# A change to a kernel

A Trainium2 kernel in Tile. Each change is traced through the code before it is run; then its result is given, and at the end why.

## The reference

~~~python
import jax, jax.numpy as jnp
from jax import lax
import numpy as np
D_MODEL = 1024
BATCH = 1
SEQ = 512
DEPTH = 1
CHUNK = 64
D_RNN = 1280
RNN_HEADS = 20
RNN_HEAD_DIM = D_RNN // RNN_HEADS
CONV_WIDTH = 4
LRU_C = 8.0
D_SGU = 1024
SGU_GROUPS = 8
SGU_GROUP_DIM = D_SGU // SGU_GROUPS
SGU_BLOCK = 128
N_BRANCH = 2
D_FF = 4 * D_MODEL
D_IN = 2 * D_RNN + 2 * D_SGU + N_BRANCH * D_MODEL
EPS = 1e-6
kernel_name = "hybrid_rglru_sgu_gated_encoder"
def rmsnorm(x, g):
    xf = x.astype(jnp.float32)
    y = xf * lax.rsqrt(jnp.mean(xf * xf, axis=-1, keepdims=True) + EPS)
    return (y * g.astype(jnp.float32)).astype(x.dtype)
def layernorm(x, g, b):
    xf = x.astype(jnp.float32)
    mu = jnp.mean(xf, axis=-1, keepdims=True)
    xc = xf - mu
    y = xc * lax.rsqrt(jnp.mean(xc * xc, axis=-1, keepdims=True) + EPS)
    return (y * g.astype(jnp.float32) + b.astype(jnp.float32)).astype(x.dtype)
def causal_depthwise_conv(x, w, b):
    s = x.shape[1]
    xp = jnp.pad(x, ((0, 0), (CONV_WIDTH - 1, 0), (0, 0)))
    y = b
    for k in range(CONV_WIDTH):
        y = y + xp[:, k:k + s, :] * w[k]
    return y
def rg_lru(x, w_a, b_a, w_x, b_x, lam):
    bsz, s, _ = x.shape
    xh = x.reshape(bsz, s, RNN_HEADS, RNN_HEAD_DIM)
    r = jax.nn.sigmoid(jnp.einsum('bshi,hij->bshj', xh, w_a) + b_a).reshape(bsz, s, D_RNN)
    i = jax.nn.sigmoid(jnp.einsum('bshi,hij->bshj', xh, w_x) + b_x).reshape(bsz, s, D_RNN)
    log_a = (-LRU_C * r.astype(jnp.float32)) * jax.nn.softplus(-lam.astype(jnp.float32))
    a = jnp.exp(log_a)
    norm = jnp.sqrt(-jnp.expm1(2.0 * log_a))
    u = norm * (i * x).astype(jnp.float32)
    def combine(left, right):
        a_l, b_l = left
        a_r, b_r = right
        return a_l * a_r, a_r * b_l + b_r
    _, h = lax.associative_scan(combine, (a, u), axis=1)
    return h.astype(x.dtype)
def spatial_gating(u, v, w_s, b_s, ln_g, ln_b):
    bsz, s, _ = u.shape
    nblk = s // SGU_BLOCK
    v = layernorm(v, ln_g, ln_b)
    vb = v.reshape(bsz, nblk, SGU_BLOCK, SGU_GROUPS, SGU_GROUP_DIM)
    chunk_id = jnp.arange(SGU_BLOCK) // CHUNK
    mask = (chunk_id[:, None] >= chunk_id[None, :]).astype(w_s.dtype)
    mixed = jnp.einsum('gts,bnsgc->bntgc', w_s * mask, vb)
    mixed = mixed + jnp.transpose(b_s)[None, None, :, :, None]
    return u * mixed.reshape(bsz, s, D_SGU)
def hybrid_layer(x, norm_mix_g, w_in, conv_w, conv_b, lru_w_a, lru_b_a, lru_w_x, lru_b_x,
                 lru_lambda, sgu_ln_g, sgu_ln_b, sgu_w_s, sgu_b_s, w_branch_a, w_branch_b,
                 w_out, norm_ffn_g, w_up, w_down):
    h = rmsnorm(x, norm_mix_g)
    proj = jnp.einsum('bsd,de->bse', h, w_in)
    cuts = np.cumsum([D_RNN, D_RNN, D_SGU, D_SGU, D_MODEL])
    x_rnn, g_rnn, u, v, gate_a, gate_b = jnp.split(proj, cuts, axis=-1)
    xr = causal_depthwise_conv(x_rnn, conv_w, conv_b)
    ya = rg_lru(xr, lru_w_a, lru_b_a, lru_w_x, lru_b_x, lru_lambda) * jax.nn.gelu(g_rnn)
    ya = jnp.einsum('bsr,rd->bsd', ya, w_branch_a)
    yb = spatial_gating(jax.nn.gelu(u), jax.nn.gelu(v), sgu_w_s, sgu_b_s, sgu_ln_g, sgu_ln_b)
    yb = jnp.einsum('bsc,cd->bsd', yb, w_branch_b)
    merged = jax.nn.sigmoid(gate_a) * ya + jax.nn.sigmoid(gate_b) * yb
    x = x + jnp.einsum('bsd,de->bse', merged, w_out)
    h2 = rmsnorm(x, norm_ffn_g)
    f = jnp.square(jax.nn.relu(jnp.einsum('bsd,df->bsf', h2, w_up)))
    return x + jnp.einsum('bsf,fd->bsd', f, w_down)
def setup_inputs(seed: int = 0) -> dict:
    key = jax.random.key(seed)
    ks = jax.random.split(key, 24)
    f32 = jnp.float32
    def nrm(k, shape, scale):
        return jax.random.normal(k, shape, f32) * scale
    a_c = jax.random.uniform(ks[7], (DEPTH, D_RNN), f32, 0.9, 0.999)
    a0 = a_c ** (1.0 / LRU_C)
    lru_lambda = jnp.log(a0) - jnp.log1p(-a0)
    return {
        "x": nrm(ks[0], (BATCH, SEQ, D_MODEL), 1.0),
        "norm_mix_g": 1.0 + nrm(ks[1], (DEPTH, D_MODEL), 0.02),
        "w_in": nrm(ks[2], (DEPTH, D_MODEL, D_IN), D_MODEL ** -0.5),
        "conv_w": nrm(ks[3], (DEPTH, CONV_WIDTH, D_RNN), CONV_WIDTH ** -0.5),
        "conv_b": nrm(ks[4], (DEPTH, D_RNN), 0.02),
        "lru_w_a": nrm(ks[5], (DEPTH, RNN_HEADS, RNN_HEAD_DIM, RNN_HEAD_DIM), RNN_HEAD_DIM ** -0.5),
        "lru_b_a": nrm(ks[6], (DEPTH, RNN_HEADS, RNN_HEAD_DIM), 0.02),
        "lru_w_x": nrm(ks[8], (DEPTH, RNN_HEADS, RNN_HEAD_DIM, RNN_HEAD_DIM), RNN_HEAD_DIM ** -0.5),
        "lru_b_x": nrm(ks[9], (DEPTH, RNN_HEADS, RNN_HEAD_DIM), 0.02),
        "lru_lambda": lru_lambda,
        "sgu_ln_g": 1.0 + nrm(ks[10], (DEPTH, D_SGU), 0.02),
        "sgu_ln_b": nrm(ks[11], (DEPTH, D_SGU), 0.02),
        "sgu_w_s": nrm(ks[12], (DEPTH, SGU_GROUPS, SGU_BLOCK, SGU_BLOCK), SGU_BLOCK ** -0.5),
        "sgu_b_s": 1.0 + nrm(ks[13], (DEPTH, SGU_GROUPS, SGU_BLOCK), 0.02),
        "w_branch_a": nrm(ks[14], (DEPTH, D_RNN, D_MODEL), D_RNN ** -0.5),
        "w_branch_b": nrm(ks[15], (DEPTH, D_SGU, D_MODEL), D_SGU ** -0.5),
        "w_out": nrm(ks[16], (DEPTH, D_MODEL, D_MODEL), D_MODEL ** -0.5),
        "norm_ffn_g": 1.0 + nrm(ks[17], (DEPTH, D_MODEL), 0.02),
        "w_up": nrm(ks[18], (DEPTH, D_MODEL, D_FF), D_MODEL ** -0.5),
        "w_down": nrm(ks[19], (DEPTH, D_FF, D_MODEL), D_FF ** -0.5),
        "final_norm_g": 1.0 + nrm(ks[20], (D_MODEL,), 0.02),
    }
def reference(x, norm_mix_g, w_in, conv_w, conv_b, lru_w_a, lru_b_a, lru_w_x, lru_b_x,
              lru_lambda, sgu_ln_g, sgu_ln_b, sgu_w_s, sgu_b_s, w_branch_a, w_branch_b,
              w_out, norm_ffn_g, w_up, w_down, final_norm_g):
    for l in range(DEPTH):
        x = hybrid_layer(x, norm_mix_g[l], w_in[l], conv_w[l], conv_b[l], lru_w_a[l], lru_b_a[l],
                         lru_w_x[l], lru_b_x[l], lru_lambda[l], sgu_ln_g[l], sgu_ln_b[l],
                         sgu_w_s[l], sgu_b_s[l], w_branch_a[l], w_branch_b[l], w_out[l],
                         norm_ffn_g[l], w_up[l], w_down[l])
    return rmsnorm(x, final_norm_g)
_first_inputs = setup_inputs
def setup_inputs(seed=0):
    import zlib
    import numpy as np
    out = dict(_first_inputs(seed))
    spreads = {}
    factors = {'norm_mix_g': 3.885,
     'lru_b_a': 60.502,
     'lru_b_x': 51.103,
     'sgu_ln_g': 36.175,
     'sgu_ln_b': 33.39,
     'sgu_b_s': 29.128,
     'norm_ffn_g': 14.147,
     'final_norm_g': 8.813,
     'conv_b': 7.129}
    for name, (base, spread) in spreads.items():
        noise = np.random.default_rng([zlib.crc32(name.encode()), seed]).standard_normal(out[name].shape)
        drawn = base * np.exp(spread * noise) if base else spread * noise
        out[name] = __import__('jax').numpy.asarray(drawn.astype(out[name].dtype))
    for name, factor in factors.items():
        out[name] = (out[name] * factor).astype(out[name].dtype)
    return out
_narrow_inputs = setup_inputs
def setup_inputs(seed=0):
    out = dict(_narrow_inputs(seed))
    wider = {'conv_b': 3.97,
     'lru_b_a': 4.02,
     'lru_b_x': 4.13,
     'sgu_ln_g': 4.03,
     'sgu_ln_b': 4.03,
     'sgu_b_s': 4.01,
     'final_norm_g': 3.35}
    for name, times in wider.items():
        mean = out[name].mean()
        out[name] = (mean + times * (out[name] - mean)).astype(out[name].dtype)
    return out
_drawn_inputs = setup_inputs
def setup_inputs(seed=0):
    import zlib
    import numpy as np
    out = dict(_drawn_inputs(seed))
    spreads = {}
    factors = {}
    for name, (base, spread) in spreads.items():
        noise = np.random.default_rng([zlib.crc32(name.encode()), seed]).standard_normal(out[name].shape)
        drawn = base * np.exp(spread * noise) if base else spread * noise
        out[name] = __import__('jax').numpy.asarray(drawn.astype(out[name].dtype))
    for name, factor in factors.items():
        out[name] = (out[name] * factor).astype(out[name].dtype)
    return out
~~~

## The kernel

This version passes the check below. Parts that the changes do not touch are left out, as marked.

~~~python
from contextlib import ExitStack
import numpy as np
import concourse.bass as bass
import concourse.tile as tile
from concourse import mybir
from concourse.masks import make_identity
from concourse._compat import with_exitstack
F32 = mybir.dt.float32
F32R = mybir.dt.float32r
AF = mybir.ActivationFunctionType
ALU = mybir.AluOpType
P = 128
T = 512
D = 1024
KT = D // P
R = 1280
RT = R // P
NB = T // P
G = 8
FF = 4096
NCH = 4
FT = FF // NCH // P
# ... lines 23 to 28 stand in the diff
)
ORDER = [(s[:-1], int(s[-1])) for s in ORDER.split()]
C_GMIX = 0
C_GFFN = C_GMIX + KT
C_CW = C_GFFN + KT
C_CB = C_CW + 4 * RT
C_BA = C_CB + RT
C_BX = C_BA + RT
C_LAM = C_BX + RT
C_BS = C_LAM + RT
NPAR = C_BS + G
PRODUCTS = ("p1", "p2", "p5", "p6", "p3", "p7", "p4")
HK = KT // 2
HT = T // 2
# ... lines 43 to 70 stand in the diff
    pad = padp.tile([P, 424], F32, name="pad")
    nc.gpsimd.memset(pad[:, 0:8], 0.0)
    x_stack, t_stack = ExitStack(), ExitStack()
    xp = x_stack.enter_context(tc.tile_pool(name="xp", bufs=24, side="right", reuse_waits="tile"))
    tp = t_stack.enter_context(tc.tile_pool(name="tp", bufs=51, reuse_waits="tile"))
    def t2(name, dt=F32, shape=None):
        return tp.tile(shape or [P, T], dt, tag="t2", name=name)
    def tx(name, dt=F32):
        return xp.tile([P, T], dt, tag="tx", name=name)
    def psum(name):
        return ps.tile([P, T], F32, tag="ps", name=name)
    par_sb = const.tile([P, NPAR], F32, name="par_sb")
    def pc(i):
        return par_sb[:, i : i + 1]
    nc.scalar.dma_start(out=par_sb, in_=par)
    ones = const.tile([P, P], F32, name="ones")
    nc.vector.memset(ones, 1.0 / D)
    warm = psum("warm")
    for _ in range(WARM):
        nc.tensor.matmul(warm[:, 0:P], ones, ones, start=True, stop=True)
    eps_t = const.tile([P, 1], F32, name="eps_t")
    nc.vector.memset(eps_t, EPS)
    first_table = const.tile([P, 1], F32, name="first_table")
    nc.scalar.activation(first_table, eps_t, AF.Sqrt)
    def split(src, hi, lo, scale=None):
        if scale is None:
            nc.scalar.activation(hi, src, AF.Copy)
            nc.vector.tensor_tensor(out=lo, in0=src, in1=hi.bitcast(F32), op=ALU.subtract)
        else:
            nc.scalar.activation(hi, src, AF.Copy, scale=scale)
            nc.vector.scalar_tensor_tensor(
                out=lo, in0=src, scalar=scale, in1=hi.bitcast(F32), op0=ALU.mult, op1=ALU.subtract
            )
    def parts(name, src, scale=None, shape=None, new=None):
        if new is None:
            hi, lo = t2(f"{name}h", F32R, shape), t2(f"{name}l", F32R, shape)
        else:
            hi, lo = new(f"{name}h", F32R), new(f"{name}l", F32R)
        split(src, hi, lo, scale)
        return hi, lo
    now = [0]
    due = {}
    mp = [None]
    def later(n, fn):
        due.setdefault(now[0] + n, []).append(fn)
    def tick():
# ... lines 117 to 173 stand in the diff
            nc.gpsimd.dma_start(out=lo, in_=src, accum_op=ALU.add)
        else:
            w = UB * P // pieces
            for i in range(pieces):
                sl = slice(i * w, (i + 1) * w)
                split(src[:, sl], hi[:, sl], lo[:, sl])
        ready[n] = (hi, lo)
    prep = [None]
    def ahead_of(n, whole):
        if prep[0] is not None:
            prep[0](n, whole)
    def item():
        n = pos[0]
# ... lines 187 to 199 stand in the diff
    def blocks(n=1):
        if block[0] == UB:
            block[:] = [0, item()]
        sl = slice(block[0] * P, (block[0] + n) * P)
        block[0] += n
        return block[1][0][:, sl], block[1][1][:, sl]
    def mm3(acc, lhs, rhs, start, stop):
        nc.tensor.matmul(acc, lhs[0], rhs[0], start=start, stop=False)
        nc.tensor.matmul(acc, lhs[0], rhs[1], start=False, stop=False)
        nc.tensor.matmul(acc, lhs[1], rhs[0], start=False, stop=stop)
    def col_tile(name, mov):
        acc = psum(name)
# ... lines 212 to 215 left out
    xts = [t2(f"xt{k}") for k in range(KT)]
    def load_x(k):
        nc.sync.dma_start(out=xts[k], in_=xT[k])
# ... lines 219 to 226 left out
    for k in range(5, KT):
        load_x(k)
    xg = [None] * KT
    ssq = t2("ssq")
# ... lines 231 to 242 left out
    r_tok = const.tile([P, NB], F32, name="r_tok")
# ... lines 244 to 251 left out
        nc.tensor.matmul(ms_b, ones, ssq, start=True, stop=True)
# ... lines 253 to 255 left out
        nc.scalar.activation(r_b, ms_b, AF.Sqrt, bias=eps_t)
# ... lines 257 to 259 left out
        acc = [psum(f"{name}{h}_{b}") for b in range(NB)]
# ... lines 261 to 273 left out
    def first(k):
# ... lines 275 to 287 left out
    rstd = const.tile([P, NB], F32, name="rstd")
# ... lines 289 to 292 left out
    def v_stats():
        for b in range(NB):
            nc.vector.bn_aggr(out=mv[:, b, :], in_=stats[:, b, :, :].rearrange("p a c -> p (a c)"))
        nc.scalar.activation(rstd, mv[:, :, 1], AF.Sqrt, bias=eps_t)
        nc.vector.reciprocal(rstd, rstd)
    def u_out(h, acc):
        for b in range(NB):
            nc.scalar.activation(u_t[b][h], acc[b], AF.Gelu_apprx_tanh, scale=r_tok[:, b : b + 1])
# ... lines 301 to 303 left out
    ident = const.tile([P, P], F32, name="ident")
    def side_loads():
        for i in range(2):
            for h in range(2):
                t = ln_sb[i][h] = t2(f"ln{i}_{h}")
                nc.scalar.dma_start(out=t, in_=ln[i : i + 1, h * T : (h + 1) * T].partition_broadcast(P))
        make_identity(nc, ident)
    def ws_in(i):
        raw = t2(f"wsr{i}")
        nc.scalar.dma_start(out=raw, in_=wsT[:, i * T : (i + 1) * T])
        nc.gpsimd.memset(raw.rearrange("p (g t) -> p g t", t=P)[64:128, :, 0:64], 0.0)
        later(1, lambda: ws.append(parts(f"ws{i}", raw)))
    def lw_in(i):
        raw = t2(f"lwr{i}")
        nc.scalar.dma_start(out=raw, in_=lruw[:, i * T : (i + 1) * T])
        later(1, lambda: lw.append(parts(f"lw{i}", raw)))
    def lru_block(j, n):
        s = (j % 2) * 2 + n
        return tuple(a[:, s * P : (s + 1) * P] for a in lw[j // 2])
    sp = const.tile([P, RT], F32, name="sp")
    ea = const.tile([P, RT], F32, name="ea")
    q = const.tile([P, RT], F32, name="q")
    q2 = const.tile([P, RT], F32, name="q2")
# ... lines 327 to 333 stand in the diff
        nc.vector.tensor_scalar(out=q, in0=ea, scalar1=2.0, scalar2=None, op0=ALU.add)
        nc.vector.reciprocal(q, q)
        nc.vector.tensor_tensor(out=q, in0=q, in1=ea, op=ALU.mult)
        nc.vector.tensor_tensor(out=q2, in0=q, in1=q, op=ALU.mult)
        nc.vector.memset(sp, 1.0 / 17.0)
        for n in range(15, 0, -2):
            nc.vector.tensor_tensor(out=sp, in0=sp, in1=q2, op=ALU.mult)
            nc.vector.tensor_scalar(out=sp, in0=sp, scalar1=1.0 / n, scalar2=None, op0=ALU.add)
        nc.vector.tensor_tensor(out=sp, in0=sp, in1=q, op=ALU.mult)
        nc.vector.tensor_scalar(out=q, in0=lam, scalar1=-1.0, scalar2=0.0, op0=ALU.mult, op1=ALU.max)
        nc.vector.scalar_tensor_tensor(out=sp, in0=sp, scalar=2.0, in1=q, op0=ALU.mult, op1=ALU.add)
        nc.vector.tensor_scalar(out=cneg, in0=sp, scalar1=-8.0, scalar2=None, op0=ALU.mult)
        nc.vector.tensor_scalar(out=cpos, in0=sp, scalar1=8.0, scalar2=None, op0=ALU.mult)
    vn = {}
    def norm_v(g):
        h, c0 = divmod(g * P, T)
        t = t2(f"vn{g}", F32, [P, NB, P])
        for b in range(NB):
            nc.vector.tensor_scalar(
                out=t[:, b, :], in0=v_t[b][h][:, c0 : c0 + P], scalar1=mv[:, b, 0:1], scalar2=rstd[:, b : b + 1],
                op0=ALU.subtract, op1=ALU.mult,
            )
        gl, bl = (ln_sb[i][h][:, c0 : c0 + P].unsqueeze(1).broadcast_to([P, NB, P]) for i in range(2))
        nc.vector.tensor_tensor(out=t, in0=t, in1=gl, op=ALU.mult)
        nc.vector.tensor_tensor(out=t, in0=t, in1=bl, op=ALU.add)
        vn[g] = parts(f"vn{g}", t, None, [P, NB, P])
    yb = [None] * G
    def mix(g):
        h, c0 = divmod(g * P, T)
        wg = tuple(a[:, (g % 4) * P : (g % 4 + 1) * P] for a in ws[g // 4])
        acc = psum(f"mix{g}")
        mm3(acc, wg, vn.pop(g), True, True)
        ybt = t2(f"ybt{g}", F32, [P, NB, P])
        for b in range(NB):
            nc.vector.scalar_tensor_tensor(
                out=ybt[:, b, :], in0=acc[:, b * P : (b + 1) * P], scalar=pc(C_BS + g),
                in1=u_t[b][h][:, c0 : c0 + P], op0=ALU.add, op1=ALU.mult,
            )
        def turn():
            tr = psum(f"ybT{g}")
            for b in range(NB):
# ... lines 375 to 380 stand in the diff
    later(2, decay)
    later(3, lambda: ws_in(0))
    acc = tok_half("v", 1)
    v_out(1, acc)
    v_stats()
    for g in range(G):
        later(1 + g - g // 4, lambda g=g: norm_v(g))
    later(1, lambda: ws_in(1))
    later(5, lambda: lw_in(0))
    acc = tok_half("u", 0)
    u_out(0, acc)
    acc = tok_half("u", 1)
    u_out(1, acc)
    for g in range(G):
        later(1 + g, lambda g=g: mix(g))
    h_t, ya = [None] * RT, [None] * RT
    def x_out(j, acc):
        xrp = tp.tile([P, T + 4], F32, tag="xrp", name=f"xrp{j}", bufs=2)
        nc.gpsimd.memset(xrp[:, 0:4], 0.0)
        nc.vector.tensor_tensor(out=xrp[:, 4:], in0=acc, in1=r_b, op=ALU.mult)
        xr = t2(f"xr{j}")
        nc.vector.tensor_scalar(
            out=xr, in0=xrp[:, 1 : 1 + T], scalar1=pc(C_CW + j), scalar2=pc(C_CB + j), op0=ALU.mult, op1=ALU.add
        )
        for k in range(1, 4):
            nc.vector.scalar_tensor_tensor(
                out=xr, in0=xrp[:, 1 + k : 1 + k + T], scalar=pc(C_CW + k * RT + j), in1=xr, op0=ALU.mult, op1=ALU.add
            )
        ya_, yb_ = t2(f"xra{j}", F32R), t2(f"xrb{j}", F32R)
        lo_h, hi_h = slice(0, 64), slice(64, P)
        nc.scalar.activation(ya_[lo_h], xr[lo_h], AF.Copy)
# ... lines 412 to 414 left out
        xs = (ya_, yb_)
# ... lines 416 to 419 left out
        acc = [psum(f"gate{j}_{n}") for n in range(2)]
# ... lines 421 to 426 left out
        for dst, n, src, o, c in (
            (rg, 0, lo_h, lo_h, C_BA), (rg, 1, hi_h, hi_h, C_BA), (ig, 0, hi_h, lo_h, C_BX), (ig, 1, lo_h, hi_h, C_BX)
        ):
            nc.scalar.activation(dst[o], acc[n][src], AF.Sigmoid, bias=par_sb[o, c + j : c + j + 1])
        a, s, w = t2(f"a{j}"), t2(f"s{j}"), t2(f"w{j}")
        nc.scalar.activation(a, rg, AF.Exp, scale=cneg[:, j : j + 1])
        nc.scalar.activation(s, rg, AF.Tanh, scale=cpos[:, j : j + 1])
# ... lines 434 to 444 left out
    def g_out(j, acc):
# ... lines 446 to 448 left out
        def prod():
            nc.vector.tensor_tensor(out=gr, in0=gr, in1=h_t[j], op=ALU.mult)
            ya[j] = parts(f"ya{j}", gr)
        later(5, prod)
    sig = {}
    mg = [None] * KT
    def gate_out(kind, j, acc):
        gs = sig[kind, j] = t2(f"{kind}s{j}")
        nc.vector.tensor_tensor(out=gs, in0=acc, in1=r_b, op=ALU.mult)
        nc.scalar.activation(gs, gs, AF.Sigmoid)
    def branch_b_out(j, acc):
        gs = sig["gb", j]
        nc.vector.tensor_tensor(out=gs, in0=acc, in1=gs, op=ALU.mult)
    def branch_a_out(j, acc):
        gs = sig["ga", j]
        nc.vector.tensor_tensor(out=gs, in0=acc, in1=gs, op=ALU.mult)
        nc.vector.tensor_tensor(out=gs, in0=gs, in1=sig["gb", j], op=ALU.add)
        mg[j] = parts(f"mg{j}", gs)
    for kind, j in ORDER:
        acc = col_tile(f"{kind}{j}", {"bb": yb, "ba": ya}.get(kind, xg))
        if kind == "x":
            x_out(j, acc)
        elif kind == "g":
            g_out(j, acc)
        elif kind == "bb":
            branch_b_out(j, acc)
        elif kind == "ba":
            branch_a_out(j, acc)
        else:
# ... lines 478 to 495 stand in the diff
            sq = t2(f"sqb{j}")
# ... lines 497 to 568 stand in the diff
            src = a_[c][f"a{th + 1}{kh + 1}"]
            hi = mp[0].tile([P, HK, HT], F32R, tag="fhfl"[2 * kh : 2 * kh + 2], name=f"fw{kh}{th}", bufs=2)
            lo = los[:, th]
            split(src, hi, lo)
            whole_f[kh, th] = (hi, lo)
# ... lines 574 to 582 stand in the diff
        first = q in ("p1", "p2", "p5")
        if first:
            bank[k] = [(pd if k == "d" else pe).tile([P, T], F32, tag=k, name=f"{q}{c}_{j}") for j in range(2)]
        w = [item(), None]
        fh, fl = fac[c, q]
        def mm(j, h):
            for kk in range(2 * h, 2 * h + 2):
                lhs = tuple(x[:, kk, j * P : (j + 1) * P] for x in (fh, fl))
                rhs = tuple(x[:, (kk - 2 * h) * T : (kk - 2 * h + 1) * T] for x in w[h])
                for n, (li, ri) in enumerate(((0, 0), (0, 1), (1, 0))):
                    nc.tensor.matmul(
                        bank[k][j], lhs[li], rhs[ri], start=first and kk == 0 and n == 0,
                        stop=kk == HK - 1 and n == 2, skip_group_check=True,
                    )
        mm(0, 0)
        mm(1, 0)
        w[1] = item()
        mm(0, 1)
        mm(1, 1)
        th, nh = {"p1": (0, 0), "p2": (0, 0), "p5": (1, 1), "p6": (0, 1), "p3": (0, 1), "p7": (1, 1), "p4": (1, 0)}[q]
# ... lines 603 to 614 stand in the diff
        def mm(b, half, k, w):
            fh, fl = (x[:, 2 * half + k, b % 2 * P : (b % 2 + 1) * P] for x in whole_f[kh, b // 2])
            wh, wl = (x[:, k * T : (k + 1) * T] for x in w)
            for n, (l, r) in enumerate(((fh, wh), (fh, wl), (fl, wh))):
                nc.tensor.matmul(
                    bank[b], l, r, start=kh == 0 and half == 0 and k == 0 and n == 0, stop=kh == 1 and half == 1 and k == 1 and n == 2
                )
        if kh == 0 or nh == 0 and not end:
            for k in range(2):
                for b in range(NB):
                    mm(b, half, k, w)
        if not end:
            return
        for b in range(NB):
            for i in range(1 - nh, 2):
                for k in range(2):
# ... lines 631 to 637 stand in the diff
                    finish(b)
    gfin, og = [None], [None, None]
    s3 = const.tile([P, NB, 2], F32, name="s3")
    r3 = const.tile([P, NB], F32, name="r3")
    def square(b, h):
        if h == 0 and b % 2 == 0:
            og[b // 2] = mp[0].tile([P, 2, 2, T], F32, tag="fa", name=f"o{b // 2}", bufs=4)
        x = xk[b][h]
        nc.scalar.activation(og[b // 2][:, b % 2, h], x, AF.Square, accum_out=s3[:, b, h : h + 1])
        nc.vector.tensor_tensor(out=x, in0=x, in1=gfin[0][:, h * T : (h + 1) * T], op=ALU.mult)
    def finish(b):
        r = r3[:, b : b + 1]
        nc.vector.tensor_tensor(out=r, in0=s3[:, b, 0:1], in1=s3[:, b, 1:2], op=ALU.add)
        nc.scalar.activation(r, r, AF.Sqrt, bias=eps_t, scale=1.0 / D)
        nc.vector.reciprocal(r, r)
        for h in range(2):
            o = og[b // 2][:, b % 2, h]
            nc.vector.tensor_scalar(out=o, in0=xk[b][h], scalar1=r, scalar2=None, op0=ALU.mult)
            (nc.sync, nc.scalar)[h].dma_start(out=out[b * P : (b + 1) * P, h * T : (h + 1) * T], in_=o)
# ... lines 657 to 672 stand in the diff
            down(*step[1:])
    assert pos[0] == len(items) and block[0] == UB
def _blocks(w, cols):
    k = w.shape[0] // P
    return [w[i * P : (i + 1) * P, c : c + P] for c in cols for i in range(k)]
def _layout(i):
    w_in, w_a, w_b, w_o, w_up, w_dn = (
        np.asarray(i[n])[0] for n in ("w_in", "w_branch_a", "w_branch_b", "w_out", "w_up", "w_down")
    )
    o_g, o_u, o_v, o_ga, o_gb = R, 2 * R, 2 * R + D, 2 * R + 2 * D, 2 * R + 3 * D
    bl = []
    for o in (o_v, o_u):
        for h in range(2):
            for k in range(KT):
                bl += [w_in[k * P : (k + 1) * P, o + h * T + c * P : o + h * T + (c + 1) * P] for c in range(4)]
    srcs = {"x": (w_in, 0), "g": (w_in, o_g), "ga": (w_in, o_ga), "gb": (w_in, o_gb), "bb": (w_b, 0), "ba": (w_a, 0)}
    for kind, j in ORDER:
# ... lines 690 to 697 stand in the diff
    for n, name in enumerate(("lru_w_a", "lru_w_x")):
        w = np.asarray(i[name])[0]
        for j in range(RT):
            for s in (slice(0, 64), slice(64, P)):
                lruw[s, 2 * j, n * 64 : n * 64 + 64] = w[2 * j]
                lruw[s, 2 * j + 1, 64 - n * 64 : P - n * 64] = w[2 * j + 1]
    def cols(a):
        return np.asarray(a).reshape(-1, P).T
    par = np.concatenate(
        [
            cols(i["norm_mix_g"]), cols(i["norm_ffn_g"]), cols(i["conv_w"]),
            cols(i["conv_b"]), cols(i["lru_b_a"]), cols(i["lru_b_x"]), cols(i["lru_lambda"]), cols(i["sgu_b_s"]),
        ],
        axis=1,
    )
# ... lines 713 to 718 stand in the diff
        "par": par,
        "ln": np.concatenate([np.asarray(i["sgu_ln_g"]), np.asarray(i["sgu_ln_b"]), np.asarray(i["final_norm_g"])[None]], axis=0),
    }
def kernel(**inputs):
    import concourse.bacc as bacc
    from concourse.bass_utils import run_bass_kernel_spmd
    nc = bacc.Bacc("TRN2", target_bir_lowering=False, num_devices=1)
    arrays, args = {}, []
    for name, a in _layout(inputs).items():
        a = np.ascontiguousarray(a)
        arrays[f"in_{name}"] = a
        args.append(nc.dram_tensor(f"in_{name}", a.shape, mybir.dt.from_np(a.dtype), kind="ExternalInput").ap())
    args.append(nc.dram_tensor("out_y", (T, D), F32, kind="ExternalOutput").ap())
    with tile.TileContext(nc, schedule_with_timeline_sim=True) as tc:
        trunk(tc, *args)
    r = run_bass_kernel_spmd(nc, [arrays], core_ids=[0])
    return np.asarray(r.results[0]["out_y"])[None]
~~~

## The check

Each version is built for the chip and then run in the instruction-level simulator with its race detector on. The run must end, and the outputs must be finite and agree with the reference within bounds. A version can fail by a data race, a semaphore race, a deadlock, NaN or inf, wrong values, a read of memory that it has not written, or a refusal by the build. The simulator fills memory that was never written with NaN and refuses most reads of bytes that still belong to an earlier tile. Tile gives a tile its slot at its first write; tiles of one tag take their slots in the order in which the code first writes them, while other ready work may be reordered; a deadlock over slots is found when the kernel is built. The race detector takes semaphore waits and drains, with what follows from them, as order. Queue order serves between TensorE's matmuls and transposes, except in the row-tile case below; on another engine it does not order a compute instruction's write after an earlier compute instruction's read, whatever the distance. It also counts as data races, when nothing orders them, two engines on one PSUM bank and 32-partition quadrant, reads included; two matmuls from different row tiles of one tiling mode into one bank and quadrant; and two Pool instructions in which different Q7 cores both read or both write the same 16 partitions, the cores being counted from each operand's start partition. A wait on an engine's compute instruction covers its earlier compute instructions. Most reads of SBUF or PSUM bytes last written under another tensor's name are refused, padding included.

## Change 1, to the kernel above

~~~diff
--- before.py
+++ after.py
@@ -23,6 +23,7 @@
 EPS = 1e-6
 UB = 8
 WARM = 10
+NRAW = 3
 ORDER = (
     "gb0 x0 gb1 g0 gb2 x1 gb3 g1 gb4 x2 bb0 g2 bb1 x3 gb5 g3 bb2 x4 gb6 g4 bb3 x5 gb7 g5 bb4 x6 ga0 g6 "
     "bb5 x7 ga1 g7 bb6 x8 ga2 g8 bb7 x9 ga3 g9 ga4 ga5 ga6 ga7 ba0 ba1 ba2 ba3 ba4 ba5 ba6 ba7"
@@ -43,28 +44,21 @@
 AHEAD = 120
 def mlp_steps():
     steps = [("up", 0, j) for j in range(FT)]
-    for c in range(NCH):
-        more = [("up", c + 1, j) for j in range(FT)] if c + 1 < NCH else []
-        if c + 1 == NCH:
-            steps += [("whole", c, kh, nh, half) for nh in range(2) for kh in range(2) for half in range(2)]
-            break
-        order = PRODUCTS
-        for q in order:
-            if c + 2 == NCH and q == "p4":
-                steps += more
-                more = []
-            steps.append(("dn", c, q))
-            n = 2 if c + 2 == NCH and q == "p3" else 1
-            steps += more[:n]
-            more = more[n:]
-        steps += more
+    for c in range(NCH - 2):
+        for q in PRODUCTS:
+            steps += [("dn", c, q), ("pr", c + 1, q)]
+    c = NCH - 2
+    for s in "d1 u1 u2 d2 u5 u6 d5 u3 d6 u7 d3 u4 d7 d4".split():
+        steps.append(("dn", c, f"p{s[1]}") if s[0] == "d" else ("pr", c + 1, f"p{s[1]}"))
+    steps += [("whole", c + 1, kh, nh, half) for nh in range(2) for kh in range(2) for half in range(2)]
     return steps
 @with_exitstack
-def trunk(ctx: ExitStack, tc: tile.TileContext, xT, wall, wdn, lruw, wsT, par, ln, out):
+def trunk(ctx: ExitStack, tc: tile.TileContext, xT, wall, wup, wdn, lruw, wsT, par, ln, out):
     nc = tc.nc
     n_units = wall.shape[0]
     const = ctx.enter_context(tc.tile_pool(name="const", bufs=1))
-    wp = ctx.enter_context(tc.tile_pool(name="wp", bufs=3))
+    wp = ctx.enter_context(tc.tile_pool(name="wp", bufs=1))
+    dp = ctx.enter_context(tc.tile_pool(name="dp", bufs=1, space=bass.MemoryType.DRAM))
     ps_stack = ExitStack()
     ps = ps_stack.enter_context(tc.tile_pool(name="ps", bufs=8, space=bass.MemoryType.PSUM, reuse_waits="tile"))
     padp = ctx.enter_context(tc.tile_pool(name="padp", bufs=1, side="right"))
@@ -117,57 +111,88 @@
         now[0] += 1
         for fn in due.pop(now[0], []):
             fn()
-    n_first = n_units - NCH * FT
-    items = [("u", u) for u in range(n_first)]
+    n_first = n_units - FT
+    items = [("u", u) for u in range(n_units)]
     steps = mlp_steps()
-    for s in steps:
-        if s[0] == "up":
-            items.append(("u", n_first + s[1] * FT + s[2]))
-        elif s[0] == "whole":
+    for s in steps[FT:]:
+        if s[0] == "whole":
             items.append(("w", s[1], f"b{s[2] + 1}{s[3] + 1}", s[4]))
         else:
-            items += [("d", s[1], s[2], h) for h in range(2)]
+            items += [(s[0], s[1], s[2], h) for h in range(2)]
     raws, ready, summed = {}, {}, set()
-    dn_raw = {}
+    held_dn = {}
     pos = [0]
+    QUADS = ("b11", "b21", "b12", "b22")
+    t_up = {}
+    def quad_dn(c, q, h):
+        return wdn[c, 2 * QUADS.index(q) + h]
+    def quad_up(c, q, h):
+        return wup[c - 1, 2 * QUADS.index(q) + h]
+    def presum(c, h, step):
+        name = lambda t: f"t_up{c}{t}{h}"
+        if step == 0:
+            for t in ("t1", "t3"):
+                t_up[c, t, h] = dp.tile([P, UB * P], F32, tag=name(t), name=name(t))
+                nc.sync.dma_start(out=t_up[c, t, h], in_=quad_up(c, "b12", h))
+        elif step == 1:
+            for t, q in (("t1", "b11"), ("t3", "b22")):
+                nc.gpsimd.dma_start(out=t_up[c, t, h], in_=quad_up(c, q, h), accum_op=ALU.add, max_dma_last_dim=UB * P * 4)
+        else:
+            t, src, q = (("t2", "t1", "b22"), ("t4", "t2", "b21"))[(step - 2) // 2]
+            if step % 2 == 0:
+                t_up[c, t, h] = dp.tile([P, UB * P], F32, tag=name(t), name=name(t))
+                nc.sync.dma_start(out=t_up[c, t, h], in_=t_up[c, src, h])
+            else:
+                nc.gpsimd.dma_start(out=t_up[c, t, h], in_=quad_up(c, q, h), accum_op=ALU.add, max_dma_last_dim=UB * P * 4)
     def load_item(n, pieces=1):
-        if n >= len(items) or items[n][0] != "u" or n in raws:
+        if n >= len(items) or n in raws:
             return
-        u = items[n][1]
-        raws[n] = wp.tile([P, UB * P], F32, tag="wraw", name=f"wraw{u}")
+        kind = items[n][0]
+        if kind == "u":
+            src = wall[items[n][1]]
+        else:
+            _, c, q, h = items[n]
+            if kind == "w":
+                src = quad_dn(c, q, h)
+            elif kind == "dn":
+                src = quad_dn(c, {"p1": "b11", "p2": "b21", "p5": "b12", "p6": "b22", "p3": "b22", "p7": "b11", "p4": "b21"}[q], h)
+            elif q in ("p1", "p2", "p3"):
+                src = quad_up(c, {"p1": "b11", "p2": "b21", "p3": "b22"}[q], h)
+            else:
+                src = t_up[c, {"p5": "t1", "p6": "t2", "p7": "t3", "p4": "t4"}[q], h]
+        if kind == "dn" and q in ("p1", "p5", "p7"):
+            if q == "p7":
+                raws[n] = held_dn[c, "p1", h]
+                return
+            raws[n] = held_dn[c, q, h] = mp[0].tile([P, UB * P], F32, tag="r" + q, name=f"r{c}{q}{h}", bufs=2)
+        else:
+            raws[n] = wp.tile([P, UB * P], F32, tag="wraw", name=f"wraw{n}", bufs=NRAW)
         w = UB * P // pieces
         for i in range(pieces):
-            nc.sync.dma_start(out=raws[n][:, i * w : (i + 1) * w], in_=wall[u][:, i * w : (i + 1) * w])
-    def load_down(c, j):
-        if c >= NCH:
-            return
-        q, h = ("b11", "b21", "b12", "b22")[j // 2], j % 2
-        t = dn_raw[c, q, h] = mp[0].tile([P, 2 * T], F32, tag="raw", name=f"raw{c}{q}{h}", bufs=8)
-        nc.sync.dma_start(out=t, in_=wdn[c, j])
+            nc.sync.dma_start(out=raws[n][:, i * w : (i + 1) * w], in_=src[:, i * w : (i + 1) * w])
     def sum_item(n):
-        if n >= len(items) or items[n][0] != "d" or n in summed:
+        if n >= len(items) or items[n][0] != "dn" or n in summed:
             return
         summed.add(n)
         _, c, q, h = items[n]
-        terms = {
-            "p5": ("b12", "b12", "b11"), "p6": ("b12", "b22", "b12"), "p7": ("b11", "b12", "b11"), "p4": ("b21", "b21", "b12")
-        }.get(q)
-        if terms:
-            out_, in0, in1 = (dn_raw[c, x, h] for x in terms)
-            nc.vector.tensor_tensor(out=out_, in0=in0, in1=in1, op=ALU.subtract)
+        if q in ("p1", "p2", "p3"):
+            return
+        b11, s = held_dn[c, "p1", h], held_dn[c, "p5", h]
+        if q == "p7":
+            nc.vector.tensor_tensor(out=b11, in0=s, in1=b11, op=ALU.subtract)
+        else:
+            nc.vector.tensor_tensor(out=s, in0=s, in1=b11 if q == "p5" else raws[n], op=ALU.add)
     def by_dma(n):
-        return n >= n_first + FT and items[n][0] == "u"
+        return items[n][0] == "pr" and items[n][3] == 0
     def split_item(n, pieces=1):
         if n >= len(items) or n in ready:
             return
+        sum_item(n)
         hi = wp.tile([P, UB * P], F32R, tag="whi", name=f"whi{n}", bufs=4)
         lo = wp.tile([P, UB * P], F32R, tag="wlo", name=f"wlo{n}", bufs=4)
-        if items[n][0] == "u":
-            src = raws.pop(n)
-        else:
-            _, c, q, h = items[n]
-            sum_item(n)
-            src = dn_raw[c, {"b11": "b11", "b21": "b21", "b12": "b12", "b22": "b22", "p1": "b11", "p2": "b21", "p5": "b12", "p6": "b12", "p3": "b22", "p7": "b11", "p4": "b21"}[q], h]
+        src = raws.pop(n)
+        if items[n][0] == "dn" and items[n][2] in ("p6", "p4"):
+            src = held_dn[items[n][1], "p5", items[n][3]]
         if by_dma(n):
             nc.scalar.activation(hi, src, AF.Copy)
             nc.scalar.activation(lo, hi.bitcast(F32), AF.Copy, scale=-1.0)
@@ -187,13 +212,14 @@
         pos[0] += 1
         ready.pop(n - 1, None)
         ahead = 3 if n < n_first - 1 else 4
-        for i in range(6):
+        far = 6 if n < n_first - 1 else 7
+        for i in range(far - 1):
             ahead_of(n + i, i < 3)
             if i < ahead:
                 split_item(n + i)
-            else:
+            elif i < 5:
                 sum_item(n + i)
-        for i in range(ahead, 6):
+        for i in range(ahead, far):
             load_item(n + i)
         return ready[n]
     block = [UB, None]
@@ -327,7 +353,7 @@
     cneg = const.tile([P, RT], F32, name="cneg")
     cpos = const.tile([P, RT], F32, name="cpos")
     def decay():
-        lam = wp.tile([P, RT], F32, tag="wraw", name="lam")
+        lam = wp.tile([P, RT], F32, tag="wraw", name="lam", bufs=NRAW)
         nc.sync.dma_start(out=lam, in_=par[:, C_LAM : C_LAM + RT])
         nc.scalar.activation(ea, lam, AF.Abs)
         nc.scalar.activation(ea, ea, AF.Exp, scale=-1.0)
@@ -375,6 +401,9 @@
                 nc.tensor.transpose(tr[:, b * P : (b + 1) * P], ybt[:, b, :], ident)
             yb[g] = parts(f"yb{g}", tr)
         later(2, turn)
+    for i in range(2 * (NCH - 1)):
+        for step in range(6):
+            later(10 + 8 * i + 2 * step, lambda i=i, step=step: presum(1 + i // 2, i % 2, step))
     acc = tok_half("v", 0, first)
     v_out(0, acc)
     later(1, side_loads)
@@ -478,18 +507,19 @@
             gate_out(kind, j, acc)
         tick()
     x_stack.close()
-    x2p = ctx.enter_context(tc.tile_pool(name="x2p", bufs=24, side="right", reuse_waits="tile"))
-    def t2x(name, dt=F32):
-        return x2p.tile([P, T], dt, tag="t2x", name=name)
-    x2, x2g = [], []
+    x2p = ctx.enter_context(tc.tile_pool(name="x2p", bufs=6, side="right", reuse_waits="tile"))
+    def t2x(name, dt=F32, shape=None):
+        return x2p.tile(shape or [P, HK, T], dt, tag="t2x", name=name)
+    x2 = [t2x(f"x2_{k}") for k in range(2)]
+    xh, xl = zip(*[(t2x(f"x2h{k}", F32R), t2x(f"x2l{k}", F32R)) for k in range(2)])
+    x2g = [(xh[k // HK][:, k % HK, :], xl[k // HK][:, k % HK, :]) for k in range(KT)]
     ssq2 = t2("ssq2")
     for j in range(KT):
-        xt = t2x(f"xres{j}")
+        xt = x2[j // HK][:, j % HK, :]
         nc.scalar.dma_start(out=xt, in_=xT[j])
         acc = col_tile(f"o{j}", mg)
         nc.vector.tensor_tensor(out=xt, in0=acc, in1=xt, op=ALU.add)
-        x2g.append(parts(f"x2{j}", xt, pc(C_GFFN + j), new=t2x))
-        x2.append(xt)
+        split(xt, *x2g[j], pc(C_GFFN + j))
         if j == 0:
             nc.scalar.activation(ssq2, xt, AF.Square)
         else:
@@ -497,72 +527,149 @@
             nc.scalar.activation(sq, xt, AF.Square)
             nc.gpsimd.tensor_tensor(out=ssq2, in0=ssq2, in1=sq, op=ALU.add)
         tick()
-    r2_b = const.tile([P, T], F32, name="r2_b")
+    r2, n2 = r_tok, rstd
     def rms_ffn():
         ms2 = pe.tile([P, T], F32, tag="e", name="ms2")
-        nc.tensor.matmul(ms2, ones, ssq2, start=True, stop=True)
-        nc.scalar.activation(r2_b, ms2, AF.Sqrt, bias=eps_t)
-        nc.vector.reciprocal(r2_b, r2_b)
+        for b in range(NB):
+            nc.tensor.matmul(
+                ms2[:, 2 * b : 2 * b + 2], ssq2[:, b * P : (b + 1) * P], ones[:, 0:2], start=True, stop=True
+            )
+        ms = ms2[:, 0 : 2 * NB].rearrange("p (b c) -> p b c", c=2)[:, :, 0]
+        nc.vector.tensor_scalar(out=r2, in0=ms, scalar1=EPS, scalar2=None, op0=ALU.add)
+        nc.vector.reciprocal(r2, r2)
+        nc.vector.tensor_scalar(out=n2, in0=r2, scalar1=-1.0, scalar2=None, op0=ALU.mult)
     later(1, rms_ffn)
     xk = [[None, None] for _ in range(NB)]
     def turn_x2(b, h):
         tr = pe.tile([P, T], F32, tag="e", name=f"x2T{b}_{h}")
         for i in range(HK):
-            nc.tensor.transpose(tr[:, i * P : (i + 1) * P], x2[h * HK + i][:, b * P : (b + 1) * P], ident)
+            nc.tensor.transpose(tr[:, i * P : (i + 1) * P], x2[h][:, i, b * P : (b + 1) * P], ident)
         xk[b][h] = mp[0].tile([P, T], F32, tag="xk", name=f"xk{b}_{h}", bufs=2 * NB)
         nc.scalar.activation(xk[b][h], tr, AF.Copy)
-    made = [0] * NCH
-    def up_out(c, j, name, acc):
-        a = a_[c]
-        made[c] += 1
+    made = set()
+    def hidden_tiles(c):
+        for kh in range(2):
+            t = mp[0].tile([P, 2, HK, HT], F32, tag="fa", name=f"f{c}_{kh}", bufs=4)
+            a_[c][f"a1{kh + 1}"], a_[c][f"a2{kh + 1}"] = t[:, 0], t[:, 1]
+            a_[c][kh] = t
+    def up_out(j, acc):
         kh, kk = divmod(j, HK)
-        if kk == 0:
-            t = mp[0].tile([P, 2, HK, HT], F32, tag="fa", name=name, bufs=4)
-            a[f"a1{kh + 1}"], a[f"a2{kh + 1}"] = t[:, 0], t[:, 1]
-            a[kh] = t
-        t = a[kh][:, :, kk, :]
-        nc.vector.scalar_tensor_tensor(
-            out=t, in0=acc.rearrange("p (a t) -> p a t", a=2), scalar=0.0,
-            in1=r2_b.rearrange("p (a t) -> p a t", a=2), op0=ALU.max, op1=ALU.mult,
-        )
+        t = a_[0][kh][:, :, kk, :]
+        y = acc.rearrange("p (a t) -> p a t", a=2)
+        nc.vector.tensor_scalar(out=t, in0=y, scalar1=0.0, scalar2=None, op0=ALU.max)
         nc.scalar.activation(t, t, AF.Square)
+        if kk == HK - 1:
+            made.update([(0, f"a1{kh + 1}"), (0, f"a2{kh + 1}")])
     def up(c, j):
-        acc = pu.tile([P, T], F32, tag="up", name=f"up{c}_{j}")
+        if j == 0:
+            hidden_tiles(0)
+        tag = ("ud", "ue")[j % 2]
+        acc = pu.tile([P, T], F32, tag=tag, name=f"up{c}_{j}")
         for k in range(KT):
             mm3(acc, blocks(), x2g[k], k == 0, k == KT - 1)
-        if c == 0:
-            later(1, lambda: up_out(c, j, f"f{c}_{j}", acc))
-            later(1, lambda: turn_x2(*divmod(j, 2)))
-        else:
-            up_out(c, j, f"f{c}_{j}", acc)
-        load_down(*divmod(c * FT + j, FT))
+        later(1, lambda: up_out(j, acc))
+        if j < HK:
+            later(1, lambda: [turn_x2(j, h) for h in range(2)])
+        if j == 5:
+            later(1, x_sums)
         tick()
+        if j == FT - 1:
+            tick()
+            x_last()
+    xf = {}
+    def x_quad(i, k):
+        return x2[k][:, :, i * HT : (i + 1) * HT]
+    def x_sums():
+        for k in range(KT):
+            t = x2[k // HK][:, k % HK, :]
+            nc.scalar.activation(t, t, AF.Copy, scale=pc(C_GFFN + k))
+        a11, a21, a12, a22 = x_quad(0, 0), x_quad(1, 0), x_quad(0, 1), x_quad(1, 1)
+        y = xf["y"] = mp[0].tile([P, HK, HT], F32, tag="fs", name="xs", bufs=1)
+        nc.vector.tensor_tensor(out=y, in0=a22, in1=a21, op=ALU.subtract)
+        xf["p5"] = tuple(mp[0].tile([P, HK, HT], F32R, tag=f"x5{n}", name=f"x5{n}", bufs=1) for n in "hl")
+        split(y, *xf["p5"])
+        nc.vector.tensor_tensor(out=a22, in0=a11, in1=a21, op=ALU.subtract)
+        nc.vector.scalar_tensor_tensor(out=y, in0=y, scalar=-1.0, in1=a11, op0=ALU.mult, op1=ALU.subtract)
+        t = t2x("x6", F32R, [P, 2, HK, HT])
+        xf["p6"] = (t[:, 0], t[:, 1])
+        split(y, *xf["p6"])
+        nc.vector.scalar_tensor_tensor(out=y, in0=a12, scalar=-1.0, in1=y, op0=ALU.mult, op1=ALU.subtract)
+        for q, i, k in (("p1", 0, 0), ("p2", 0, 1), ("p4", 1, 1), ("p7", 1, 0)):
+            xf[q] = tuple(t[k][:, :, i * HT : (i + 1) * HT] for t in (xh, xl))
+    def x_last():
+        split(x_quad(1, 1), *xf["p7"])
+        t = t2x("x3", F32R, [P, 2, HK, HT])
+        xf["p3"] = (t[:, 0], t[:, 1])
+        split(xf["y"], *xf["p3"])
+    ubank = {}
+    def product(c, q):
+        k = {"p1": "ud", "p6": "ud", "p7": "ud", "p4": "ud", "p2": "ue", "p5": "ue", "p3": "ue"}[q]
+        first = q in ("p1", "p2", "p5")
+        if q == "p1":
+            hidden_tiles(c)
+        if first:
+            ubank[k] = [pu.tile([P, T], F32, tag=k, name=f"{q}u{c}_{j}") for j in range(2)]
+        fh, fl = xf[q]
+        a = a_[c]
+        for h in range(2):
+            w = item()
+            for i in range(2):
+                acc = ubank[k][h][:, i * HT : (i + 1) * HT]
+                for kk in range(HK):
+                    sl = slice((i * HK + kk) * P, (i * HK + kk + 1) * P)
+                    for n, (l, r) in enumerate(((w[0], fh), (w[0], fl), (w[1], fh))):
+                        nc.tensor.matmul(
+                            acc, l[:, sl], r[:, kk, :], start=first and kk == 0 and n == 0,
+                            stop=kk == HK - 1 and n == 2, skip_group_check=True,
+                        )
+            d, e = (ubank.get(x, (None, None))[h] for x in ("ud", "ue"))
+            def half(t):
+                return t[:, 2 * h : 2 * h + 2, :].rearrange("p a t -> p (a t)")
+            with tc.high_priority(offset=AHEAD):
+                if q in ("p1", "p6", "p5"):
+                    nc.scalar.activation(half(a[{"p1": "a11", "p6": "a12", "p5": "a22"}[q]]), e if q == "p5" else d, AF.Copy)
+                elif q == "p4":
+                    nc.vector.tensor_scalar(out=half(a["a21"]), in0=d, scalar1=0.0, scalar2=None, op0=ALU.max)
+                else:
+                    x = half(a[{"p2": "a11", "p3": "a12", "p7": "a22"}[q]])
+                    nc.vector.tensor_tensor(out=x, in0=d if q == "p7" else e, in1=x, op=ALU.add)
+        x = {"p2": "a11", "p3": "a12", "p7": "a22", "p4": "a21"}.get(q)
+        if x:
+            if q == "p4":
+                nc.scalar.activation(a[x], a[x], AF.Square)
+            else:
+                nc.vector.scalar_tensor_tensor(
+                    out=a[x], in0=a[x], scalar=0.0, in1=a[x], op0=ALU.max if q == "p2" else ALU.min, op1=ALU.mult
+                )
+            made.add((c, x))
     fsum, fac, bank = set(), {}, {}
     def factor_sum(c, q):
         if (c, q) in fsum:
             return
         fsum.add((c, q))
         a = a_[c]
-        if q in ("p5", "p6"):
-            a["s" + q[1]] = mp[0].tile([P, HK, HT], F32, tag="fs", name=f"s{c}{q}", bufs=2)
-        for out_, in0, in1, op in {
-            "p5": [("s5", "a21", "a22", ALU.add)],
-            "p6": [("s6", "s5", "a11", ALU.subtract)],
-            "p3": [("a12", "a12", "s6", ALU.subtract)],
-            "p7": [("a11", "a11", "a21", ALU.subtract)],
-        }.get(q, []):
-            nc.vector.tensor_tensor(out=a[out_], in0=a[in0], in1=a[in1], op=op)
+        if q == "p5":
+            s = a["s"] = mp[0].tile([P, HK, HT], F32, tag="fs", name=f"s{c}", bufs=1)
+            nc.vector.tensor_tensor(out=s, in0=a["a22"], in1=a["a21"], op=ALU.subtract)
+        elif q == "p6":
+            s = a["s"]
+            nc.vector.scalar_tensor_tensor(out=s, in0=s, scalar=-1.0, in1=a["a11"], op0=ALU.mult, op1=ALU.subtract)
+        elif q == "p3":
+            x = a["a12"]
+            nc.vector.scalar_tensor_tensor(out=x, in0=x, scalar=-1.0, in1=a["s"], op0=ALU.mult, op1=ALU.subtract)
+        elif q == "p7":
+            nc.vector.tensor_tensor(out=a["a11"], in0=a["a11"], in1=a["a21"], op=ALU.subtract)
     def factor(c, q):
         if (c, q) in fac:
             return
         factor_sum(c, q)
-        src = a_[c][{"p1": "a11", "p2": "a12", "p5": "s5", "p6": "s6", "p3": "a12", "p7": "a11", "p4": "a22"}[q]]
+        src = a_[c][{"p1": "a11", "p2": "a12", "p5": "s", "p6": "s", "p3": "a12", "p7": "a11", "p4": "a22"}[q]]
         hi, lo = (mp[0].tile([P, HK, HT], F32R, tag=f"f{x}", name=f"f{x}{c}{q}", bufs=2) for x in "hl")
         split(src, hi, lo)
         fac[c, q] = (hi, lo)
     whole_f, held = {}, []
     def factor_whole(c, kh):
-        if (kh, 0) in whole_f or made[c] < (kh + 1) * HK:
+        if (kh, 0) in whole_f or not made.issuperset([(c, f"a1{kh + 1}"), (c, f"a2{kh + 1}")]):
             return
         los = mp[0].tile([P, 2, HK, HT], F32R, tag="fa", name=f"lw{kh}", bufs=4)
         for th in range(2):
@@ -574,9 +681,10 @@
     def hidden(n, whole):
         if whole and n < len(items) and items[n][0] == "w":
             factor_whole(items[n][1], int(items[n][2][1]) - 1)
-        if n < len(items) and items[n][0] == "d" and items[n][3] == 0:
+        if n < len(items) and items[n][0] == "dn" and items[n][3] == 0:
             c, q = items[n][1:3]
-            if made[c] >= (HK if q == "p1" else FT):
+            need = {"p1": ["a11"], "p2": ["a12"]}.get(q, ["a11", "a12", "a21", "a22"])
+            if made.issuperset([(c, x) for x in need]):
                 (factor if whole else factor_sum)(c, q)
     def down(c, q):
         k = {"p1": "d", "p6": "d", "p7": "d", "p4": "d", "p2": "e", "p5": "e", "p3": "e"}[q]
@@ -603,12 +711,18 @@
         for j in range(2):
             x = xk[2 * th + j][nh]
             with tc.high_priority(offset=AHEAD):
-                nc.vector.tensor_tensor(out=x, in0=bank[k][j], in1=x, op=ALU.add)
+                b = 2 * th + j
+                nc.vector.scalar_tensor_tensor(
+                    out=x, in0=bank[k][j], scalar=(n2 if nh else r2)[:, b : b + 1], in1=x, op0=ALU.mult, op1=ALU.add
+                )
     def whole(c, kh, nh, half):
         w = item()
+        if kh == 0 and half == 0 and nh == 0:
+            gfin[0] = mp[0].tile([P, D], F32, tag="rp1", name="gfin", bufs=2)
+            nc.scalar.dma_start(out=gfin[0], in_=ln[2:3, :].partition_broadcast(P))
         if kh == 0 and half == 0:
             for b in range(NB):
-                pool, tag = ((pe, "e"), (pd, "d"), (pu, "up"))[nh * (1 + b // 2)]
+                pool, tag = ((pe, "e"), (pu, "ue"), (pd, "d"), (pu, "ud"))[2 * nh + b // 2]
                 bank[b] = pool.tile([P, T], F32, tag=tag, name=f"w{nh}_{b}")
         end = kh == 1 and half == 1
         held.append(w)
@@ -631,7 +745,9 @@
                     mm(b, i, k, held[i - 2])
             x = xk[b][nh]
             with tc.high_priority(offset=AHEAD):
-                nc.vector.tensor_tensor(out=x, in0=bank[b], in1=x, op=ALU.add)
+                nc.vector.scalar_tensor_tensor(
+                    out=x, in0=bank[b], scalar=r2[:, b : b + 1], in1=x, op0=ALU.mult, op1=ALU.add
+                )
                 square(b, nh)
             if nh == 1:
                 with tc.high_priority(offset=AHEAD * (b + 2)):
@@ -657,16 +773,16 @@
     t_stack.close()
     ps_stack.close()
     pd = ctx.enter_context(tc.tile_pool(name="pd", bufs=2, space=bass.MemoryType.PSUM, reuse_waits="tile"))
-    pe = ctx.enter_context(tc.tile_pool(name="pe", bufs=4, space=bass.MemoryType.PSUM, reuse_waits="tile"))
+    pe = ctx.enter_context(tc.tile_pool(name="pe", bufs=2, space=bass.MemoryType.PSUM, reuse_waits="tile"))
     pu = ctx.enter_context(tc.tile_pool(name="pu", bufs=2, space=bass.MemoryType.PSUM, reuse_waits="tile"))
     mp[0] = ctx.enter_context(tc.tile_pool(name="mp", bufs=1, reuse_waits="tile"))
-    gfin[0] = mp[0].tile([P, D], F32, tag="gfin", name="gfin")
-    nc.scalar.dma_start(out=gfin[0], in_=ln[2:3, :].partition_broadcast(P))
     a_ = [{} for _ in range(NCH)]
     prep[0] = hidden
     for step in steps:
         if step[0] == "up":
             up(*step[1:])
+        elif step[0] == "pr":
+            product(*step[1:])
         elif step[0] == "whole":
             whole(*step[1:])
         else:
@@ -690,8 +806,9 @@
         w, o = srcs[kind]
         bl += _blocks(w, [o + j * P])
     bl += _blocks(w_o, range(0, D, P))
-    bl += _blocks(w_up, range(0, FF, P))
+    bl += _blocks(w_up, range(0, FF // NCH, P))
     wall = np.stack(bl).reshape(-1, UB, P, P).transpose(0, 2, 1, 3).reshape(-1, P, UB * P)
+    wup = w_up.reshape(2, 4, P, NCH, 2, 2, 2, P)[:, :, :, 1:].transpose(3, 4, 0, 5, 2, 6, 1, 7).reshape(NCH - 1, 8, P, UB * P)
     wdn = w_dn.reshape(NCH, 2, 2, 2, P, 2, T).transpose(0, 1, 5, 2, 4, 3, 6).reshape(NCH, 2, 2, 2, P, 2 * T)
     wdn = wdn.transpose(0, 2, 1, 3, 4, 5).reshape(NCH, 8, P, 2 * T)
     lruw = np.zeros((P, 2 * RT, P), np.float32)
@@ -713,6 +830,7 @@
     return {
         "xT": np.asarray(i["x"])[0].T.reshape(KT, P, T),
         "wall": wall,
+        "wup": wup,
         "wdn": wdn,
         "lruw": lruw.reshape(P, -1),
         "wsT": np.asarray(i["sgu_w_s"])[0].transpose(2, 0, 1).reshape(P, -1),
~~~

### Trace

1. Hunks in order.
- `NRAW = 3`: names the raw-weight slot count.
- `mlp_steps`, `trunk`: new "pr" steps, argument `wup`, DRAM pool `dp`.
- Items: `presum` builds `t_up` in DRAM. `load_item` covers all kinds, with tags `wraw` (3), `rp1` and `rp5` (2 each). `sum_item` adds in place.
- `item`: loads up to 6 ahead for late items.
- `decay`: `lam` gets `bufs=NRAW`.
- Presum scheduling through `later`.
- `x2p`: 6 slots of 8 KiB. `x2`, `xh`, `xl` become grouped tiles.
- `rms_ffn`: token-wise `r2`, `n2` in `r_tok`, `rstd`.
- `up`, `x_sums`, `x_last`, `product`: new tags `ud`, `ue`, `x5h`, `x5l`, and `fs` with one slot.
- Factor signs, `made` as a set, `down` and `whole` scaling, banks in `whole`, PSUM pools, host layout.

2. Layout of `wup`. The transpose gives (chunk, FF half, D half, h, p, i, kk, m). `QUADS` order b11, b21, b12, b22 therefore means index 2·(FF half) + (D half), so b21 is D half 2, FF half 1. In `product`, column block `(i * HK + kk) * P` runs 0 to 7 and matches (i, kk). The output block is 2h+i, and `half` takes `t[:, 2 * h : 2 * h + 2, :]`. Indices agree. The wall now holds 64 up blocks, which is FT = 8 units, as `n_first = n_units - FT` expects.

3. Do the signs come out? `presum` forms t1 = b12+b11, t3 = b12+b22, t2 = t1+b22, t4 = t2+b21. The x side gives p5 = a22−a21, p6 = −(a22−a21)−a11, p3 = −a12−p6, p7 = a11−a21. This is the seven-product scheme with a11, a21, b11 and b22 negated, so C11 and C21 come out positive and C12 and C22 negated. `ALU.max` for a11 and a21 (with Square for a21) and `ALU.min` times itself for a12 and a22 give relu squared in each case. In `down`, `n2` undoes the sign for nh = 1. The row factor r² may move past relu squared, and `r2` is 1/(ms+EPS). The algebra is right provided each bank really accumulates.

4. Does the in-place weight sum keep its versions? Per h, `s` goes b12, t1 (p5), t2 (p6), t4 (p4), and p7 takes s−b11 while s is t2. For c = 0, dn p5 h0 at item m and dn p6 h0 at m+4: at item m the loop splits m to m+3 before `sum_item(m+4)`. p7 precedes p4 in both step orders. Versions hold.

5. Could slots cycle? `wraw`: at `load_item(n+6)` items up to n+3 are already split, leaving n+4 and n+5, so three slots serve. `rp1` of c+1 is loaded 6 items ahead of its dn p1, while the old one's p7 split lies 8 items before that point. `x2p` has 6 slots holding x2 (2), xh (2), xl (2). The seventh tile, x6, is written after the last read of `x2[0]` (`in1=a11`). The eighth, x3, is written after `split(x_quad(1, 1), *xf["p7"])`, the last read of `x2[1]`. `fs`: y's last read is in `x_last`, and s0 waits for all of chunk 0 in `made`. No cycle is visible in the printed lines.

6. PSUM count: d 2, e 2, ud 2, ue 2, total 8 banks. SBUF: `mp` loses the 32 KiB of `raw` and 4 KiB of one `fs` slot, and its 4 KiB of `gfin` moves into `rp1`. It gains 16 KiB of rp1/rp5 and 8 KiB of x5. It shrinks.

7. `rms_ffn` issues four matmuls of two columns into one bank, each `start=True, stop=True`. A later start clears bits, not data, and nothing accumulates there, so the readings survive. Legal.

8. Now the same question for `product`. The call is
`start=first and kk == 0 and n == 0`, inside `for i in range(2)`, with `acc = ubank[k][h][:, i * HT : (i + 1) * HT]`.
One bank of 512 fp32 columns holds two groups of 256 columns. The PSUM page of the Trainium skill states that a first matmul clears the written bits of the whole 2 KiB bank on the quadrants it writes, whichever columns it covers, and that a matmul without the flag overwrites where the bit is clear.

Trip p1, c = 1, h = 0: i = 0, kk = 0, n = 0 starts, so all bits clear and columns 0 to 255 become set. The remaining 11 matmuls accumulate, giving P1 in columns 0 to 255. Next i = 1, kk = 0, n = 0 has start true again: every bit of the bank clears, including columns 0 to 255, and only 256 to 511 are set. The i = 0 group is complete, so its data stays, and the Copy into a11 is right.

Does anything need those bits later? p6 maps to the same `ubank["ud"]`, with `first` false. Its i = 0, kk = 0, n = 0 matmul finds columns 0 to 255 clear and overwrites P1. Columns 256 to 511 still have bits and hold P1+P6. So a12's blocks kk = 0 (h = 0) and kk = 2 (h = 1) receive P6 in place of P1+P6. p7 and p4 then accumulate on the reduced sum, so a22 and a21 lack P1 in the same blocks.

The `ue` bank repeats it: p5 at i = 1 clears the bits of i = 0, and p3 overwrites P5, so a12 also loses P5 there. Could a hidden write restore the bits? No PE write to those tiles lies between: `d` and `e` are read by ScalarE and VectorE, which leave the bits alone. `skip_group_check=True` does not alter bits.

9. Does `down` share this? There each matmul covers `bank[k][j]` whole, 512 columns, with one start per bank. `whole` and chunk 0's `up` likewise. Only chunks 1 to 3 of the up product suffer.

10. Are the results finite? P1, P6 and the others are ordinary sums. The overwritten elements hold finite products, and the squares stay finite. Half of the blocks of a12, a21 and a22 in three of four chunks miss whole products as large as the answer, far past rounding, and the final norm does not undo that.

11. Remaining places. `presum` DMAs run on DRAM tiles, whose dependencies Tile orders; the highest `later` count is 60, against 16 ticks from the four `tok_half` calls plus 52 ORDER ticks plus 8 from the output loop plus 8 from up, with chunk 1's presums done by about 28. What `max_dma_last_dim` does is not shown. `x_last` overwrites the a21 split only after chunk 0's last matmul in code order. `gfin` reuses an `rp1` slot after c = 2's p7.

12. Weighing: no build refusal, race or deadlock shows in the printed lines. The repeated start inside a shared bank holds on every schedule, since TensorE keeps program order there. The forecast is finite but wrong output.

Verdict before the run: it gives wrong values (chance of passing: 9 in 100).

### Result

The version gave wrong values.

~~~text
output 0 (1, 512, 1024): relative error 6.586e-01 (under 2e-2 is asked for); farthest at (0, 126, 663): -24.755910873413086 for 11.332772254943848
~~~

## Trying a fix

Step 8 found this fault. The relative error 6.586e-01 against 2e-2, with -24.755910873413086 for 11.332772254943848, is the finite but wrong output of `product` starting twice per `ubank[k][h]` bank. The repair must leave one start per bank, at `i == 0`.

~~~diff
--- before.py
+++ after.py
@@ -620,5 +620,5 @@
                     for n, (l, r) in enumerate(((w[0], fh), (w[0], fl), (w[1], fh))):
                         nc.tensor.matmul(
-                            acc, l[:, sl], r[:, kk, :], start=first and kk == 0 and n == 0,
+                            acc, l[:, sl], r[:, kk, :], start=first and i == 0 and kk == 0 and n == 0,
                             stop=kk == HK - 1 and n == 2, skip_group_check=True,
                         )
~~~

The start at `i == 0` clears the whole bank, so the first matmul at `i == 1` finds its columns clear and overwrites stale data. Both halves then keep their bits for p6, p7, p4 and p3. TensorE order keeps this safe, and no tile or byte count changes. The remaining risk is a hidden slip in weight sums, signs or versions; recomputing the seven products gives C11 and C21 positive and C12 and C22 negated, as the code expects. Chance of passing: 90 in 100.

The patched version passed the check.

The pass confirms that one start per bank, at `i == 0`, is enough for the simulator; the patched version was not run on a chip. This cures the fault: the second column group's first matmul now overwrites through clear bits and leaves the first group's bits set. It gives up nothing of the change and adds no wait. The printed code shows no other place to mend: `down` and `whole` use each bank at full width.

## Why change 1 failed

The deciding rule stands on the PSUM page of the Trainium skill: a starting matmul clears the written bits, not the data, of the whole 2 KiB bank on the quadrants it writes. Before the change each up accumulator was one group over a full bank, and no later product continued it. By that page trn2 behaves the same and raises no error, so a chip would give wrong values too.

The trace in hindsight. Step 8 decided it; its blocks (kk = 0 and kk = 2) and its 11 remaining matmuls recount. Two counts are off. Step 11 gives `up` 8 ticks, but the call with `j == FT - 1` ticks twice, so there are 9, which only adds room for the presums. Step 5 puts the `p7` split 8 items before the next chunk's dn p1 or its load, but 8 is the distance between the two dn items; `split_item` runs 3 items ahead, so the split comes 11 items before that dn p1 and 5 before its load. The split still comes first, so step 5's conclusion on `rp1` stands. The patched version differs from the failing one only in the start flag, so its pass settles the doubts closed in steps 3 to 7 and 11 as far as the simulator goes: signs, in-place sums, slots, PSUM count and the `t_up` order. What `max_dma_last_dim` does stays open beyond that pass.

To carry over. When a change splits a PSUM bank into column groups that several later matmul passes continue, check that no start falls in that bank and 32-partition quadrant while another group there is still to be continued, since each start clears the other group's bits and the next pass then overwrites it. One start, on the first matmul issued there, is enough when the groups use disjoint columns. `skip_group_check=True` gives no protection.
